# A change to a kernel

A Trainium2 kernel in Tile. Each change is traced through the code before it is run; then its result is given, and at the end why.

## The inputs

From the reference program:

~~~python
D_MODEL = 1024
BATCH = 1
SEQ = 256
DEPTH = 2
CTX_LEN = 256
GRID_W = 64
HEAD_DIM = 64
N_Q_HEADS = 4
N_KV_HEADS = 2
Q_PER_KV = N_Q_HEADS // N_KV_HEADS
Q_W = N_Q_HEADS * HEAD_DIM
KV_W = N_KV_HEADS * HEAD_DIM
FOURIER_GROUPS = 4
FOURIER_GROUP_W = 64
F_W = FOURIER_GROUPS * FOURIER_GROUP_W
N_BRANCH = 4
BRANCH_W = 256
IN_W = 3 * (Q_W + 2 * KV_W) + F_W + N_BRANCH * D_MODEL
Q_BLOCK = 128
WINDOW = 128
NA_KH_MAX = 8
NA_KW = 16
ROPE_THETA = 10000.0
N_EXPERTS = 16
EXPERT_FF = 1024
EC_CAPACITY = 2
N_MOD = 6
DN_ALPHA = (2 * DEPTH) ** 0.25
DN_BETA = (8 * DEPTH) ** -0.25
LN_EPS = 1e-6
RMS_EPS = 1e-6
NEG_INF = -1e30
kernel_name = "hybrid_gated_mixers_ec_moe_dit"
_drawn_inputs = setup_inputs
def setup_inputs(seed: int = 0) -> dict:
    key = jax.random.key(seed)
    ks = jax.random.split(key, 22)
    L, D, E, F = DEPTH, D_MODEL, N_EXPERTS, EXPERT_FF
    def nrm(k, shape, s):
        return jax.random.normal(k, shape, jnp.float32) * s
    return {
        "x": nrm(ks[0], (BATCH, SEQ, D), 1.0),
        "c": nrm(ks[1], (BATCH, D), 1.0),
        "ctx": nrm(ks[2], (BATCH, CTX_LEN, D), 1.0),
        "c_ctx": nrm(ks[3], (D,), 1.0),
        "w_mod": nrm(ks[4], (L, D, N_MOD * D), 0.5 * D ** -0.5),
        "b_mod": nrm(ks[5], (L, N_MOD * D), 0.02),
        "w_in": nrm(ks[6], (L, D, IN_W), D ** -0.5),
        "qk_gain": 1.0 + nrm(ks[7], (L, 2, HEAD_DIM), 0.1),
        "sink_logit": nrm(ks[8], (L, N_Q_HEADS), 0.5),
        "na_rpb": nrm(ks[9], (L, N_Q_HEADS, 2 * NA_KH_MAX - 1, 2 * NA_KW - 1), 0.5),
        "w_branch": nrm(ks[10], (L, N_BRANCH, BRANCH_W, D), DN_BETA * BRANCH_W ** -0.5),
        "w_out": nrm(ks[11], (L, D, D), DN_BETA * D ** -0.5),
        "ln1_g": 1.0 + nrm(ks[12], (L, D), 0.1),
        "ln1_b": nrm(ks[13], (L, D), 0.02),
        "w_router": nrm(ks[14], (L, D, E), D ** -0.5),
        "w_gate": nrm(ks[15], (L, E, D, F), D ** -0.5),
        "w_up": nrm(ks[16], (L, E, D, F), D ** -0.5),
        "w_down": nrm(ks[17], (L, E, F, D), DN_BETA * F ** -0.5),
        "ln2_g": 1.0 + nrm(ks[18], (L, D), 0.1),
        "ln2_b": nrm(ks[19], (L, D), 0.02),
    }
def setup_inputs(seed=0):
    import zlib
    import numpy as np
    out = dict(_drawn_inputs(seed))
    spreads = {}
    factors = {'ctx': 8.0,
     'c_ctx': 4.642,
     'b_mod': 8.0,
     'qk_gain': 8.0,
     'sink_logit': 171.72,
     'na_rpb': 8.0}
    for name, (base, spread) in spreads.items():
        noise = np.random.default_rng([zlib.crc32(name.encode()), seed]).standard_normal(out[name].shape)
        drawn = base * np.exp(spread * noise) if base else spread * noise
        out[name] = __import__('jax').numpy.asarray(drawn.astype(out[name].dtype))
    for name, factor in factors.items():
        out[name] = (out[name] * factor).astype(out[name].dtype)
    return out
~~~

## The kernel

This version passes the check below. Parts that the changes do not touch are left out, as marked.

~~~python
import math
from collections import deque
from contextlib import ExitStack, contextmanager
import concourse.bass as bass
import concourse.tile as tile
from concourse import mybir
from concourse._compat import with_exitstack
F32 = mybir.dt.float32
F32R = mybir.dt.float32r
AF = mybir.ActivationFunctionType
OP = mybir.AluOpType
AX = mybir.AxisListType.X
PSUM = bass.MemoryType.PSUM
D = 1024
S = 256
L = 2
NE = 16
CAP = 32
FF = 1024
NA = 2 * 8 - 1
NB = 2 * 16 - 1
ALPHA = (2 * L) ** 0.25
EPS = 1e-6
GATE0 = 1792
MIX = {"a": (0, 512), "f": (512, 256), "c": (768, 512), "d": (1280, 512)}
BR = {"a": 0, "f": 1, "c": 2, "d": 3}
CONST_COLS = {}
# ... lines 28 to 32 left out
N_CONST = _o
# ... lines 34 to 75 left out
def trunk(ctx: ExitStack, tc: tile.TileContext, x, c, ctx_in, c_ctx, w_mod, b_mod, w_in, qk_gain,
# ... lines 77 to 79 left out
    V, A, G, T = nc.vector, nc.scalar, nc.gpsimd, nc.tensor
    ctx.enter_context(tc.manual_schedule(engines={mybir.EngineType.SP, mybir.EngineType.Pool}))
    one = ctx.enter_context(tc.tile_pool(name="one", bufs=1))
    pool = ctx.enter_context(tc.tile_pool(name="pool", bufs=1))
    psum = ctx.enter_context(tc.tile_pool(name="psum", bufs=1, space=PSUM))
    N_RAW, N_W8, N_T2 = 4, 7, 7
    N4 = {"b4": 10, "p": 2, "pt": 2}
    def raw_t(shape):
        return pool.tile(shape, F32, name="raw", tag="raw", bufs=N_RAW)
    def w8(shape, dt=F32):
        return pool.tile(shape, dt, name="w8", tag="w8", bufs=N_W8)
    def b4(shape, tag="b4", dt=F32):
        return pool.tile(shape, dt, name=tag, tag=tag, bufs=N4[tag])
    def big(shape, tag, dt=F32):
        return pool.tile(shape, dt, name=tag, tag=tag, bufs=1)
    def t2(shape, dt=F32):
        return pool.tile(shape, dt, name="t2", tag="t2", bufs=N_T2)
    def st(shape, dt=F32):
        return pool.tile(shape, dt, name="st", tag="st", bufs=11)
    def ps_mm(shape=(128, 512)):
        return psum.tile(list(shape), F32, name="mm", tag="mm", bufs=4)
    def ps_t(shape=(128, 512)):
        return psum.tile(list(shape), F32, name="pt", tag="pt", bufs=2)
    def ps_s():
        return psum.tile([128, 2, 512], F32, name="ps", tag="ps", bufs=1)
    def bcast_row(ap, n):
        return bass.AP(tensor=ap.tensor, offset=ap.offset, ap=[[0, 128], [1, n]])
    idsel = one.tile([128, 144], F32, name="idsel")
# ... lines 108 to 112 left out
    cst = one.tile([128, N_CONST], F32, name="cst")
    def const(n):
        a, b = CONST_COLS[n]
        return cst[:, a:b]
# ... lines 117 to 120 left out
    ones = one.tile([128, 128], F32, name="ones")
    V.memset(ones, 1.0)
    neg_half = one.tile([128, 8], F32, name="nhalf")
    V.memset(neg_half, -0.5)
    c_st = one.tile([128, 8, 38], F32, name="c_st")
    V.memset(c_st, 0.0)
    bT, modT, lnT = [], [], []
    for l in range(L):
        bT.append(one.tile([128, 48], F32, name=f"bT{l}"))
        modT.append(one.tile([128, 12, 4, 2], F32, name=f"modT{l}"))
        lnT.append(one.tile([128, 4, 8], F32, name=f"lnT{l}"))
    affp = one.tile([128, 2, 2, NE], F32, name="affp")
    def load_bias(l):
        bsrc = t2([48, 128])
        G.dma_start(bsrc, b_mod[l].rearrange("(k p) -> k p", p=128))
        p = ps_t([128, 48])
        T.transpose(p, bsrc, ident[0:48, 0:48])
        V.tensor_copy(bT[l], p)
        lsrc = t2([32, 128])
        for n, v in enumerate((ln1_g, ln1_b, ln2_g, ln2_b)):
            G.dma_start(lsrc[8 * n:8 * n + 8], v[l].rearrange("(k p) -> k p", p=128))
        p = ps_t([128, 32])
        T.transpose(p, lsrc, ident[0:32, 0:32])
        V.tensor_copy(lnT[l].rearrange("p n k -> p (n k)"), p)
    def silu_c():
        e = t2([16, 128])
        A.activation(e, csrc, AF.Exp, scale=-1.0)
        V.tensor_scalar(e, e, 1.0, None, op0=OP.add)
        V.reciprocal(e, e)
        V.tensor_mul(e, e, csrc)
        p = ps_t([128, 2, 8])
        T.transpose(p.rearrange("p j k -> p (j k)"), e, ident[0:16, 0:16])
        V.tensor_copy(c_st[:, :, 6:8].rearrange("p k j -> p j k"), p)
    RAW = {}
    def mod_raw(l, ch):
        out_ = []
        for hf in range(2):
            def go(t, hf=hf):
                nc.sync.dma_start(t, w_mod[l, hf * 512:hf * 512 + 512, ch * 512:ch * 512 + 512]
                                  .rearrange("(k p) n -> p k n", p=128))
            out_.append((("mod", l, ch, hf), [128, 4, 512], go))
        return out_
# ... lines 163 to 177 left out
    def mod_acc(l, ch):
        q, grp = ch % 4, ch // 4
        if (l, "acc") not in mrows:
            mrows[l, "acc"] = ps_mm()
        p = mrows[l, "acc"]
        for r in range(2):
            for g in range(4):
                kt = 4 * r + g
                T.matmul(p[g * 32:g * 32 + 32, :], c_st[:, kt, 6 - 2 * q:38 - 2 * q], RAW["mod", l, ch, r][:, g, :],
                         start=q == 0 and r == 0, stop=q == 3 and r == 1)
    def mod_fin(l, grp):
        mrows[l, grp] = t2([128, 512])
        A.activation(mrows[l, grp], mrows[l, "acc"], AF.Copy)
        mod_tr(l, grp)
    def mod_tr(l, grp):
        p = ps_t([128, 4, 8])
        for g in range(4):
            T.matmul(p[:, g], mrows[l, grp][:, g * 128:g * 128 + 128], sel[:, 0:8], start=True, stop=True)
        mt = modT[l][:, 4 * grp:4 * grp + 4]
        V.tensor_tensor(mt, p.rearrange("p g (q j) -> p q g j", j=2),
                        bT[l][:, grp * 16:grp * 16 + 16].rearrange("p (q g) -> p q g", g=4).unsqueeze(3)
                        .to_broadcast([128, 4, 4, 2]), op=OP.add)
        for ch in (2, 3, 8, 9):
            if ch // 4 == grp:
                V.tensor_scalar(modT[l][:, ch], modT[l][:, ch], 1.0, None, op0=OP.add)
    AB = {}
    def affine(l, half):
        ab = one.tile([128, 2, 8, 2], F32, name=f"ab{l}{half}")
        sh, sc_ = (modT[l][:, 2 * m:2 * m + 2].rearrange("p c g j -> p (c g) j") for m in (3 * half, 3 * half + 1))
        if l == 0 and half == 0:
            V.tensor_copy(ab[:, 0], sc_)
            V.tensor_copy(ab[:, 1], sh)
        else:
            g_, b_ = (lnT[l][:, 0], lnT[l][:, 1]) if half else (lnT[l - 1][:, 2], lnT[l - 1][:, 3])
            V.tensor_tensor(ab[:, 0], sc_, g_.unsqueeze(2).to_broadcast([128, 8, 2]), op=OP.mult)
            V.tensor_tensor(ab[:, 1], sc_, b_.unsqueeze(2).to_broadcast([128, 8, 2]), op=OP.mult)
            V.tensor_tensor(ab[:, 1], ab[:, 1], sh, op=OP.add)
        AB[l, half] = ab
    def mod_a(l, half, kt, j):
        return AB[l, half][:, 0, kt, j:j + 1]
    def mod_b(l, half, kt, j):
        return AB[l, half][:, 1, kt, j:j + 1]
    gbc = {}
    def g_bcast(l, m, j):
        t = b4([128, D])
        gbc[l, m, j] = t
        for n in range(2):
            p = ps_mm()
            for g in range(4):
                T.matmul(p[:, g * 128:g * 128 + 128],
                         modT[l][:, 2 * m + n, g, j:j + 1].to_broadcast([128, 128]), ident,
                         start=True, stop=True)
            A.activation(t[:, n * 512:n * 512 + 512], p, AF.Copy)
    def in_raw(l, m):
# ... lines 232 to 234 left out
            def go(t):
                nc.sync.dma_start(t, w_in[l, :, c0:c0 + n].rearrange("(k p) n -> p k n", p=128))
            return [(("in", l, m, 0), [128, 8, 256], go)]
        for hf in range(2):
            def go(t, hf=hf):
                nc.sync.dma_start(t, w_in[l, hf * 512:hf * 512 + 512, c0:c0 + n]
                                  .rearrange("(k p) n -> p k n", p=128))
            res.append((("in", l, m, hf), [128, 4, 512], go))
        return res
    def gate_raw(l, i, dp):
        c0 = GATE0 + i * D + dp * 256
        def go(t):
            nc.sync.dma_start(t, w_in[l, :, c0:c0 + 256].rearrange("(k p) n -> p k n", p=128))
        return (("gate", l, i, dp), [128, 8, 256], go)
    def wb_raw(l, i):
        def go(t):
            nc.sync.dma_start(t, w_branch[l, i].rearrange("(k p) n -> p k n", p=128))
        return (("wb", l, i), [128, 2, D], go)
    def wo_raw(l, n, hf):
        def go(t):
            nc.sync.dma_start(t, w_out[l, hf * 512:hf * 512 + 512, n * 512:n * 512 + 512]
                              .rearrange("(k p) n -> p k n", p=128))
        return (("wo", l, n, hf), [128, 4, 512], go)
    def ex_raw(l, e, kind, q):
        w = {"g": w_gate, "u": w_up, "d": w_down}[kind]
        rows = w[l, e, q * 256:q * 256 + 256, :].rearrange("(k p) n -> p k n", p=128)
        def go(t):
            if isinstance(t, list):
                for k in range(2):
                    nc.sync.dma_start(t[k], rows[:, k])
            else:
                nc.sync.dma_start(t, rows)
        return (("ex", l, e, kind, q), [128, 2, D], go)
    def ex_w(l, e, kind, k):
        t = RAW["ex", l, e, kind, k // 2]
        return t[k % 2] if isinstance(t, list) else t[:, k % 2]
    def load_h():
        st_["h"] = []
        for t in range(4):
            h = b4([128, D], "pt" if t % 2 else "p")
            src = x[0] if t < 2 else ctx_in[0]
            nc.sync.dma_start(h, src[(t % 2) * 128:(t % 2) * 128 + 128, :])
            st_["h"].append(h)
    events = []
    def ev(fn, raws=(), lead=None):
        events.append((fn, list(raws)))
    split_done = {}
    tail = {}
    @contextmanager
    def inorder(*engines):
        with ExitStack() as es:
            for e in engines:
                if e in tail:
                    es.enter_context(tc.issue_after(tail[e]))
            start = len(nc.cur_bb.bb.instructions)
            yield
        for i in nc.cur_bb.bb.instructions[start:]:
            if i.engine in engines:
                tail[i.engine] = i
    def split(key, src, alloc):
        shape = list(src.shape)
        hi, lo = alloc(shape), alloc(shape)
        with inorder(mybir.EngineType.Activation):
            A.activation(hi, src, AF.Copy)
        V.tensor_tensor(lo, src, hi.bitcast(F32), op=OP.subtract)
        split_done[key] = (hi, lo)
    def ws(shape):
        return b4(shape, dt=F32R)
    def wbs(shape, dt=F32R):
        return pool.tile(shape, dt, name="wbs", tag="wbs", bufs=4)
    st_ = {}
    flags = set()
    def main(fn, *args):
        with inorder(mybir.EngineType.PE):
            return fn(*args)
    def small_loads(l):
        gq = pool.tile([128, 2, 64], F32, name="gq", tag="gq")
        G.dma_start(gq, bass.AP(tensor=qk_gain.tensor, offset=qk_gain.offset + l * 128, ap=[[0, 128], [1, 128]]))
        snk = pool.tile([128, 2, 4], F32, name="snk", tag="snk")
        G.dma_start(snk[:, 0], bass.AP(tensor=sink_logit.tensor, offset=sink_logit.offset + l * 4, ap=[[0, 128], [1, 4]]))
        V.tensor_scalar(snk[:, 1], snk[:, 0], 8.0, None, op0=OP.mult)
        wr = one.tile([128, 25, NE], F32, name="wr", tag="wr")
        end = 8 + 8 * (L - l)
        G.memset(wr[:, end:end + 1], 0.0)
        G.dma_start(wr[:, 0:8], w_router[l].rearrange("(k p) e -> p k e", p=128))
        st_["small"] = {"gq": gq, "snk": snk, "wr": wr}
    def layer(l):
        last = l == L - 1
        NT = 2 if last else 4
        NTOK = NT * 128
        hs = st_.get("h")
        loc = {}
        def ut_alloc():
            loc["uh"] = [w8([128, 4, 512], F32R) for _ in range(2)]
            loc["ul"] = [w8([128, 4, 512], F32R) for _ in range(2)]
# ... lines 330 to 342 left out
        def uh(kt, a, b):
            return loc["uh"][kt // 4][:, kt % 4, a:b]
        def ul(kt, a, b):
            return loc["ul"][kt // 4][:, kt % 4, a:b]
# ... lines 347 to 384 left out
        def post_alloc(m):
            qk[m] = (big([128, 4, 512], "q8", F32R), big([128, 3, 512], "k8", F32R))
            vv[m] = pool.tile([128, 4, 128], F32, name="v", tag="v", bufs=1)
        def rope(src, t, nh):
            b = t2([128, 6, 64])[:, 0:nh]
            cb = cos_t[:, t].unsqueeze(1).to_broadcast([128, nh, 64])
            s4 = src.rearrange("p h (f b d) -> p h f b d", f=2, b=2)
            b4_ = b.rearrange("p h (f b d) -> p h f b d", f=2, b=2)
            sn = sin_t[:, t].rearrange("p (f b d) -> p f b d", f=2, b=2)
            for blk in range(2):
                V.tensor_tensor(b4_[:, :, :, blk], s4[:, :, :, 1 - blk],
                                sn[:, :, blk].unsqueeze(1).to_broadcast([128, nh, 2, 16]), op=OP.mult)
            V.tensor_tensor(src, src, cb, op=OP.mult)
            V.tensor_tensor(src, src, b, op=OP.add)
# ... lines 399 to 453 left out
        def br_alloc(m):
            br[BR[m]] = w8([128, 2, 2, NTOK], F32R)
        def br_out(m, src, kv, ts):
            hi, lo = br[BR[m]][:, 0, kv, ts], br[BR[m]][:, 1, kv, ts]
            A.activation(hi, src, AF.Copy)
            V.tensor_tensor(lo, src, hi.bitcast(F32), op=OP.subtract)
        def scores(m, u):
            qT, kT = qk[m]
            s = ps_s()
            def qk_mm(dst, h, t, k0, k1):
                kv = h // 2
                r = slice(64 * kv, 64 * kv + 64)
                ts = slice(t * 128, t * 128 + 128)
                T.matmul(dst, qT[:, h, ts], kT[:, kv, k0:k1], start=True, stop=False)
                T.matmul(dst, qT[r, h, ts], kT[r, 2, k0:k1], start=False, stop=True)
            nm, rs = st([128, 8]), st([128, 8])
            P = b4([128, 2, 512], "p")
# ... lines 471 to 515 left out
        def p_tr(m, u):
            P = loc["P", m, u]
# ... lines 518 to 557 left out
        def units():
            us = [("lat", t, kv) for t in range(2) for kv in range(2)]
            if not last:
                us += [("ctx", t) for t in (2, 3)]
            return us
        def fourier_a(s):
            g = loc["g"]
            AS = b4([128, 2, 512])
            for ct in range(2):
                p = ps_t()
                for t in range(2):
                    T.matmul(p, g[:, 2 * s + t, ct * 128:ct * 128 + 128], cs_t[:, t], start=t == 0, stop=t == 1)
                (A.activation(AS[:, ct], p, AF.Copy) if ct else V.tensor_copy(AS[:, ct], p))
            loc["as", s] = AS
        def fourier_b(s):
            AS = loc["as", s]
            o = ps_t([128, 2, 256])
            for ct in range(2):
                T.matmul(o[:, ct], const("cc"), AS[:, ct, 0:256], start=True, stop=False)
                T.matmul(o[:, ct], const("sc"), AS[:, ct, 256:512], start=False, stop=True)
            br_out("f", o, slice(0, 2), slice(s * 256, s * 256 + 256))
        mg = {}
        def gate_mm(i, dt):
            hi, lo = split_done["gate", l, i, dt]
            p = ps_mm([128, NTOK])
            n = 0
            for kt in range(8):
                for ww, uu in ((hi, uh), (lo, uh), (hi, ul)):
                    T.matmul(p, ww[:, kt], uu(kt, 0, NTOK), start=n == 0, stop=n == 23)
                    n += 1
            loc["gp"] = p
        def prod_mm(i, dt):
            hi, lo = split_done["wb", l, i, dt // 2]
            o = (dt % 2) * 128
            p = ps_mm([128, NTOK])
            n = 0
            for k in range(2):
                for ww, j in ((hi, 0), (lo, 0), (hi, 1)):
                    T.matmul(p, ww[:, k, o:o + 128], br[i][:, j, k], start=n == 0, stop=n == 5)
                    n += 1
            return p
        def gate_post(i, dt, gp, pp):
            e = t2([128, NTOK])
            A.activation(e, gp, AF.Tanh, scale=0.5)
            q = 1024 // NTOK
            if i == ORDER[0]:
                if dt % q == 0:
                    mg[dt // q] = b4([128, q, NTOK])
                V.scalar_tensor_tensor(mg[dt // q][:, dt % q], e, 1.0, pp, op0=OP.add, op1=OP.mult)
            else:
                V.scalar_tensor_tensor(e, e, 1.0, pp, op0=OP.add, op1=OP.mult)
                m = mg[dt // q][:, dt % q]
                G.tensor_tensor(m, m, e, op=OP.add)
        def merged_split(hf):
            q = 1024 // NTOK
            if hf == 0 or not last:
                loc["m", hf] = w8([128, 8 if last else 4, NTOK], F32R), w8([128, 8 if last else 4, NTOK], F32R)
            for k in range(4):
                dt = 4 * hf + k
                hi, lo = merged(dt)
                src = mg[dt // q][:, dt % q]
                A.activation(hi, src, AF.Copy, scale=0.5)
                V.scalar_tensor_tensor(lo, src, 0.5, hi.bitcast(F32), op0=OP.mult, op1=OP.subtract)
            if hf:
                flags.add(("merged", l))
        def merged(dt):
            return [m[:, dt if last else dt % 4] for m in loc["m", 0 if last else dt // 4]]
        def ln_rows(key, g_, b_):
            t = (b4([128, D]), b4([128, D]))
            G.dma_start(t[0], bcast_row(g_, D))
            G.dma_start(t[1], bcast_row(b_, D))
            loc[key] = t
        def residual(dst, z, key):
            g_, b_ = loc[key]
            V.scalar_tensor_tensor(dst, z, ALPHA, g_, op0=OP.mult, op1=OP.mult)
            V.scalar_tensor_tensor(dst, b_, ALPHA, dst, op0=OP.mult, op1=OP.add)
        def y_mm(n, t):
            p = ps_mm()
            k = 0
            for kt in range(8):
                hi, lo = split_done["wo", l, n, kt // 4]
                mh, ml = merged(kt)
                ts = slice(t * 128, t * 128 + 128)
                for aa, bb in ((mh, hi), (mh, lo), (ml, hi)):
                    T.matmul(p, aa[:, ts], bb[:, kt % 4], start=k == 0, stop=k == 23)
                    k += 1
            return p
        def y_post(n, t, p):
            h = st_["h"][t]
            s = slice(n * 512, n * 512 + 512)
            tmp = wbs([128, 512], F32)
            V.tensor_tensor(tmp, p, gbc[l, 2, t // 2][:, s], op=OP.mult)
            if l == 0:
                V.scalar_tensor_tensor(h[:, s], h[:, s], ALPHA, tmp, op0=OP.mult, op1=OP.add)
            else:
                V.tensor_tensor(h[:, s], h[:, s], tmp, op=OP.add)
            if n == 0:
                loc["bn", t] = st([128, 2, 6])
            V.bn_stats(loc["bn", t][:, n], h[:, s])
        def ln_stats(bn):
            ag = st([128, 4])
            V.bn_aggr(ag[:, 0:2], bn)
            V.tensor_scalar(ag[:, 2:3], ag[:, 1:2], EPS, None, op0=OP.add)
            G.tensor_tensor(ag[:, 3:4], ag[:, 2:3], neg_half[:, 0:1], op=OP.pow)
            return ag[:, 0:1], ag[:, 3:4]
        def normalise(h, bn):
            mu, rstd = ln_stats(bn)
            V.tensor_scalar(h, h, mu, rstd, op0=OP.subtract, op1=OP.mult)
        NS = NT // 2
        def route_weights():
            wr, red = loc["wr"], t2([128, 2, NS, 2, NE])
            for s in range(NS):
                wa = wr[:, 8 + 8 * s:16 + 8 * s]
                sc_, sh = (AB[l, 1][:, i, :, s:s + 1].to_broadcast([128, 8, NE]) for i in range(2))
                V.tensor_tensor(wa, wr[:, 0:8], sc_, op=OP.mult)
                tmp = t2([128, 8, NE])
                V.tensor_tensor(tmp, wr[:, 0:8], sh, op=OP.mult)
                for i, w in enumerate((wa, tmp)):
                    V.tensor_reduce(red[:, 0, s, i], w.rearrange("p k e -> p e k"), axis=AX, op=OP.add)
            p = ps_t([128, NS, 2, NE])
            T.matmul(p, ones, red[:, 0], start=True, stop=True)
            A.activation(red[:, 1, :, 0], p[:, :, 0], AF.Copy, scale=-1.0)
            A.activation(red[:, 1, :, 1], p[:, :, 1], AF.Copy)
            loc["rc"] = red
        def route(t):
            h = st_["h"][t]
            s = t // 2
            mu, rstd = ln_stats(loc["bn", t])
            p = ps_mm([128, 128])
            u = b4([128, 8, 128])
            for hf in range(2):
                pt = ps_t([128, 4, 128])
                for k in range(4):
                    T.transpose(pt[:, k], h[:, (4 * hf + k) * 128:(4 * hf + k) * 128 + 128], ident)
                dst = u[:, 4 * hf:4 * hf + 4]
                (A.activation(dst, pt, AF.Copy) if hf else V.tensor_copy(dst, pt))
            V.tensor_scalar(h, h, mu, rstd, op0=OP.subtract, op1=OP.mult)
            for kt in range(8):
                g, w = kt % 4, 8 + 8 * s + kt
                T.matmul(p[g * 32:g * 32 + 32], loc["wr"][:, w:w + 2].rearrange("p k e -> p (k e)"), u[:, kt],
                         start=kt < 4, stop=kt >= 4)
            part = t2([128, 128])
            A.activation(part, p, AF.Copy)
            lg = ps_t([128, NE])
            T.matmul(lg, part, sel, start=True, stop=True)
            rc = loc["rc"][:, 1, s]
            sm, e, z = st([128, 4]), st([128, NE]), st([128, NE])
            V.scalar_tensor_tensor(z, rc[:, 0], mu, lg, op0=OP.mult, op1=OP.add)
            V.scalar_tensor_tensor(z, z, rstd, rc[:, 1], op0=OP.mult, op1=OP.add)
            V.tensor_reduce(sm[:, 0:1], z, axis=AX, op=OP.max, negate=True)
            A.activation(e, z, AF.Exp, bias=sm[:, 0:1], accum_out=sm[:, 1:2])
            V.reciprocal(sm[:, 2:3], sm[:, 1:2])
            V.tensor_scalar(affp[:, t % 2, s], e, sm[:, 2:3], None, op0=OP.mult)
        def choose_rows(s):
            p = ps_t([NE, 256])
            for t in range(2):
                T.transpose(p[:, t * 128:t * 128 + 128], affp[:, t, s], ident)
            cur = t2([NE, 256])
            V.tensor_copy(cur, p)
            loc["cur", s] = cur
        def choose_top(s):
            cur = loc["cur", s]
            m8 = st([NE, 8])
            for r in range(CAP // 8):
                V.max(m8, cur)
                V.match_replace(cur, m8, cur, -1.0)
            V.tensor_scalar(cur, cur, -1.0, None, op0=OP.is_equal)
        def choose_slots(s):
            cur = loc["cur", s]
            p = ps_t([128, 2, NE])
            for t in range(2):
                T.transpose(p[:, t], cur[:, t * 128:t * 128 + 128], ident[0:NE, 0:NE])
            mk = pool.tile([128, 2, NE], F32, name="mk", tag="mk", bufs=2)
            V.tensor_copy(mk, p)
            p = ps_t([128, 2, NE])
            T.matmul(p[:, 0], const("tri"), mk[:, 0], start=True, stop=True)
            T.matmul(p[:, 1], ones, mk[:, 0], start=True, stop=False)
# ... lines 735 to 737 left out
        W = 32 * NS
        def onehot(gr, s):
            if s == 0:
                loc["oh", gr] = t2([128, NS, 2, 4, 32])
            for t in range(2):
                V.tensor_tensor(loc["oh", gr][:, s, t],
                                loc["mk", s][:, t, 4 * gr:4 * gr + 4].unsqueeze(2).to_broadcast([128, 4, 32]),
                                const("iota").unsqueeze(1).to_broadcast([128, 4, 32]), op=OP.is_equal)
        def gather(gr, s, pr):
            if s == 0 and pr == 0:
                loc["xs", gr] = [b4([128, 4, 4, W]) for g in range(2)]
                loc["rows"] = big([128, NS, 2, 512], "q8")
            xs = loc["xs", gr]
            es = slice(2 * pr, 2 * pr + 2)
            aside = NS == 2 and gr == s == pr == 0
            pg = ps_mm() if gr == 0 and pr == 0 else ps_s()[:, 0]
            for t in range(2):
                for n in range(2):
                    T.matmul(pg[n * 64:n * 64 + 64], loc["oh", gr][:, s, t, es].rearrange("p e c -> p (e c)"),
                             st_["h"][2 * s + t][:, n * 512:n * 512 + 512], start=t == 0, stop=t == 1)
            rows = loc["rows"][:, s, pr]
            if aside:
                A.activation(rows, pg, AF.Copy)
            else:
                V.tensor_copy(rows[:, 0:256], pg[:, 0:256])
                A.activation(rows[:, 256:512], pg[:, 256:512], AF.Copy)
            p = (ps_mm if gr == 0 and pr == 0 else ps_t)([128, 4, 2, 2, 32])
            for q in range(4):
                T.transpose(p[:, q].rearrange("p n e c -> p (n e c)"), rows[:, q * 128:q * 128 + 128], ident)
            for n in range(2):
                for q in range(4):
                    kt = 4 * n + q
                    dst = xs[n][:, q, es, s * 32:s * 32 + 32]
                    if q % 2 or aside:
                        A.activation(dst, p[:, q, n], AF.Identity, scale=mod_a(l, 1, kt, s), bias=mod_b(l, 1, kt, s))
                    else:
                        V.tensor_scalar(dst, p[:, q, n], mod_a(l, 1, kt, s), mod_b(l, 1, kt, s),
                                        op0=OP.mult, op1=OP.add)
        def scat_mat(gr):
            ow = t2([128, NS, 2, 4, 32])
            for s in range(NS):
                for t in range(2):
                    G.tensor_tensor(ow[:, s, t], loc["oh", gr][:, s, t],
                                    affp[:, t, s, 4 * gr:4 * gr + 4].unsqueeze(2).to_broadcast([128, 4, 32]),
                                    op=OP.mult)
            p = ps_t([128, NS, 2, 128])
            for s in range(NS):
                for t in range(2):
                    T.transpose(p[:, s, t], ow[:, s, t].rearrange("p e c -> p (e c)"), ident)
            sm = wbs([128, NS, 2, 128], F32)
            A.activation(sm, p, AF.Copy)
            loc["sm", gr] = sm
            y = big([128, NS, D], "k8")
            loc["y", gr] = [y[:, s] for s in range(NS)]
        moe = {}
        def swiglu(n, pg, pu):
            a = t2([n, 512])
            A.activation(a, pg, AF.Tanh, scale=0.5)
            V.scalar_tensor_tensor(a, a, 1.0, pg, op0=OP.add, op1=OP.mult)
            V.scalar_tensor_tensor(a, a, 0.5, pu, op0=OP.mult, op1=OP.mult)
            return a
        def gu0(e):
            xs = loc["xs", e // 4]
            pg, pu = ps_mm(), ps_mm()
            for kt in range(8):
                for kind, p in (("g", pg), ("u", pu)):
                    w = ex_w(l, e, kind, kt)
                    for fh in range(2):
                        T.matmul(p[fh * 64:fh * 64 + 64], xs[kt // 4][:, kt % 4, e % 4],
                                 w[:, fh * 512:fh * 512 + 512], start=kt == 0, stop=kt == 7)
            return swiglu(128, pg, pu)
# ... lines 809 to 828 left out
        def gu1(e):
            xs = loc["xs", e // 4]
            p = ps_mm()
            for kt in range(8):
                for j, kind in enumerate(("g", "u")):
                    w = ex_w(l, e, kind, kt)
                    for fh in range(2):
                        r = j * 64 + fh * 32
                        T.matmul(p[r:r + 32], xs[kt // 4][:, kt % 4, e % 4],
                                 w[:, fh * 512:fh * 512 + 512], start=kt == 0, stop=kt == 7)
            return swiglu(64, p[0:64], p[64:128])
# ... lines 840 to 856 left out
        def scat(gr):
            for s in range(NS):
                for t in range(2):
                    p = ps_s()
                    for dh in range(2):
                        T.matmul(p[:, dh], loc["sm", gr][:, s, t], loc["y", gr][s][:, dh * 512:dh * 512 + 512],
                                 start=True, stop=True)
                    pv_ = p.rearrange("p a b -> p (a b)")
                    m = moe[2 * s + t]
                    V.tensor_tensor(m, m, pv_, op=OP.add)
        def moe_start(t):
            moe[t] = b4([128, D])
            residual(moe[t], st_["h"][t], "ln1")
# ... lines 870 to 884 left out
        ORDER = (1, 0, 2, 3)
        fill = deque()
        def f_(fn, raws=(), mark=None):
            fill.append((fn, list(raws), mark))
        marks = set()
        def run_fill(n):
            for _ in range(n):
                if fill:
                    fn, raws, mark = fill.popleft()
                    ev(fn, raws)
                    if mark:
                        marks.add(mark)
        def until(mark):
            while mark not in marks:
                run_fill(1)
        def post_fill(m):
            def go(k):
                if k == 0:
                    post_alloc(m)
                    post_norm(m, 0)
                if k:
                    post_vec(m, k - 1)
                    post_tr(m, k - 1)
                if k < 3:
                    post_norm(m, k + 1)
            for k in range(5):
                f_(lambda k=k: go(k))
# ... lines 912 to 915 left out
                def go(k=k):
                    if k == 0:
                        br_alloc(m)
                    if 1 <= k <= n:
                        p_tr(m, us[k - 1])
                    if k >= 2:
                        pv(m, us[k - 2])
                    if k < n:
                        scores(m, us[k])
                f_(go, mark=("br", BR[m]) if k == n + 1 else None)
        if l == 0:
            def start():
                silu_c()
                load_bias(0)
            ev(start)
            for ch in range(4):
                ev(lambda ch=ch: mod_acc(0, ch), mod_raw(0, ch))
                if ch == 2:
                    ev(lambda: None, [(("x",), None, lambda _: load_h())])
            ev(lambda: mod_fin(0, 0))
            ev(lambda: affine(0, 0))
        ev(ut_alloc)
        ahead = set()
        def load_now(r):
            ahead.add(r[0])
            ev(lambda: None, [r])
        if last:
            for r in in_raw(l, "a"):
                load_now(r)
            for ch in range(4, 8):
                ev(lambda ch=ch: mod_acc(l, ch), mod_raw(l, ch))
        for kt in range(8):
# ... lines 948 to 952 left out
        def base():
            ln_rows("ln0", ln2_g[l - 1], ln2_b[l - 1])
            for t in range(2):
                residual(st_["h"][t], st_["h"][t], "ln0")
        modq = deque([(1, ch) for ch in range(8, 12)] if last else [])
        if l == 0:
            for ch in range(4, 12):
                modq.append((0, ch))
            for ch in range(4):
                modq.append((1, ch))
        def filler(dt):
            run_fill(-(-len(fill) // (8 - dt)))
            if modq and (dt == 3 if last else dt % 2 == 0):
                ll, ch = modq.popleft()
                if (ll, ch) == (1, 0):
                    ev(lambda: load_bias(1))
                ev(lambda: mod_mm(ll, ch), mod_raw(ll, ch))
                if ch % 4 == 3:
                    ev(lambda: mod_tr(ll, ch // 4))
        def proj(m):
            rs = {r[0][3]: r for r in in_raw(l, m)}
            n = MIX[m][1]
            def sp(kp):
                key = ("in", l, m, 0 if m == "f" else kp // 2)
                k0 = 2 * kp if m == "f" else 2 * (kp % 2)
                need = [rs[key[3]]] if (kp == 0 or (m != "f" and kp == 2)) and key not in ahead else []
                ev(lambda: split(("in", l, m, kp), RAW[key][:, k0:k0 + 2], ws), need)
            sp(0)
            for kp in range(4):
                if kp < 3:
                    sp(kp + 1)
                ev(lambda kp=kp: main(proj_unit, m, kp))
            if m == "f":
                ev(br_alloc_f)
                for s in range(NS):
                    ev(lambda s=s: fourier_a(s))
                    ev(lambda s=s: fourier_b(s))
# ... lines 990 to 993 left out
        def br_alloc_f():
            br_alloc("f")
        pend = [None]
        def gate(i):
            until(("br", i))
            def sp(dt):
                dp, d2 = divmod(dt, 2)
                r = gate_raw(l, i, dp)
                if dt == 0 and ("wb", l, i) not in ahead:
                    ev(lambda: None, [wb_raw(l, i)])
                ev(lambda: split(("gate", l, i, dt), RAW[r[0]][:, :, d2 * 128:d2 * 128 + 128], ws),
                   [] if d2 else [r])
                if d2 == 0:
                    ev(lambda: split(("wb", l, i, dp), RAW["wb", l, i][:, :, dp * 256:dp * 256 + 256], wbs))
            sp(0)
            for dt in range(8):
                def unit(dt=dt):
                    main(gate_mm, i, dt)
                    pp = main(prod_mm, i, dt)
                    prev, pend[0] = pend[0], (i, dt, loc["gp"], pp)
                    if prev:
                        gate_post(*prev)
                if dt < 7:
                    sp(dt + 1)
                ev(unit)
                filler(dt)
            def flush():
                prev, pend[0] = pend[0], None
                gate_post(*prev)
            ev(flush)
        if last:
            ev(lambda: mod_fin(l, 1))
        proj("a")
        proj("f")
        gate(1)
        if last:
            ev(base)
        proj("c")
        gate(0)
        f_(bias_table)
        proj("d")
        gate(2)
        gate(3)
        while fill:
            run_fill(1)
        if l == 0:
            ev(load_h)
        def prep():
            for j in range(NS):
                g_bcast(l, 2, j)
            affine(l, 1)
            route_weights()
        ev(prep)
        ev(lambda: merged_split(0))
        def sp_wo(n, hf):
            r = wo_raw(l, n, hf)
            tiles = [lambda sh: w8(sh, F32R), lambda sh: big(sh, "wbr", F32R) if hf else w8(sh, F32R)]
            ev(lambda: split(r[0], RAW[r[0]], lambda sh: tiles.pop(0)(sh)), [r])
        for hf in range(2):
            sp_wo(0, hf)
        ev(lambda: merged_split(1))
        yp = [None]
        def y_done(n, t, p):
            y_post(n, t, p)
            if n == 1:
                route(t)
        for n in range(2):
            for t in range(NT):
                def unit(n=n, t=t):
                    p = main(y_mm, n, t)
                    prev, yp[0] = yp[0], (n, t, p)
                    if prev:
                        y_done(*prev)
                    if t == 3 and n == 1:
                        choose_rows(0)
                        choose_top(0)
                ev(unit)
                if n == 0 and t == NT - 1:
                    for hf in range(2):
                        sp_wo(1, hf)
        def y_last():
            y_done(*yp[0])
            choose_rows(NS - 1)
            choose_top(NS - 1)
            if NS == 2:
                choose_slots(0)
                onehot(0, 0)
                gather(0, 0, 0)
            choose_slots(NS - 1)
            onehot(0, NS - 1)
            gather(0, NS - 1, 0)
        ev(y_last)
        def moe_prep():
            for j in range(NS):
                g_bcast(l, 5, j)
            ln_rows("ln1", ln1_g[l], ln1_b[l])
            for t in range(NT):
                moe_start(t)
        gu, down = (gu1, down1) if last else (gu0, down0)
        for e in range(NE):
            gus = [ex_raw(l, e, k, q) for q in range(4) for k in ("g", "u")]
# ... lines 1095 to 1097 left out
            def s1(e=e, box=box):
                box["a"] = gu(e)
            ev(s1, gus)
            if e == 0:
                for s in range(NS):
                    ev(lambda s=s: gather(0, s, 1))
                ev(lambda: scat_mat(0))
                ev(moe_prep)
            if e == 2 and not last:
                ev(lambda: small_loads(l + 1))
            if e % 4 == 0 and e:
                ev(lambda gr=gr: scat(gr - 1))
            if 0 < e % 4 <= NS and e < 12:
                ev(lambda gr=gr, s=e % 4 - 1: onehot(gr + 1, s))
                for pr in range(2):
                    ev(lambda gr=gr, s=e % 4 - 1, pr=pr: gather(gr + 1, s, pr))
                if e % 4 == NS:
                    ev(lambda gr=gr: scat_mat(gr + 1))
            def s2(e=e, box=box):
                down(e, box["a"])
            ev(s2, ds)
        if last:
            ev(lambda: ln_rows("ln2", ln2_g[l], ln2_b[l]))
        ev(lambda: scat(3))
        for t in range(NT):
            ev(lambda t=t: moe_end(t))
        def finish():
            st_["h"] = [moe[t] for t in range(NT)]
            if not last:
                affine(l + 1, 0)
        ev(finish)
    for l in range(L):
        layer(l)
    LEAD = 16
    flat = [(j, r) for j, (fn, rs) in enumerate(events) for r in rs]
    ring = ["raw"] * N_RAW + ["wbr"] + ["w8"] * N_W8
    first = (["k8", "b4", "b4"], ["k8", "b4"])
    pos, used, n_ex = 0, 0, 0
    for j, (fn, rs) in enumerate(events):
        used += len(rs)
        while pos < min(len(flat), used + LEAD):
            key, shape, go = flat[pos][1]
            if shape is None:
                go(None)
            elif key[0] == "ex":
                lx = key[1]
                tag = first[lx][n_ex] if n_ex < len(first[lx]) else ring[(n_ex - len(first[lx])) % len(ring)]
                if ("merged", lx) not in flags or tag in ("w8", "wbr") and ("wo", lx, 1, 1) not in split_done:
                    break
                n_ex += 1
                RAW[key] = (raw_t(shape) if tag == "raw" else w8(shape) if tag == "w8"
                            else [b4([128, D]), b4([128, D])] if tag == "b4" else big(shape, tag))
                go(RAW[key])
            else:
                n_ex = 0
                RAW[key] = big(shape, "wbr") if key[0] == "wb" else raw_t(shape)
                go(RAW[key])
            pos += 1
        fn()
_INS = ['x', 'c', 'ctx', 'c_ctx', 'w_mod', 'b_mod', 'w_in', 'qk_gain', 'sink_logit', 'na_rpb', 'w_branch',
        'w_out', 'ln1_g', 'ln1_b', 'w_router', 'w_gate', 'w_up', 'w_down', 'ln2_g', 'ln2_b']
_OUTS = [((1, 256, 1024), 'float32')]
def kernel(**inputs):
# ... lines 1161 to 1168 left out
    for name, a in [(n, _np.ascontiguousarray(inputs[n])) for n in _INS] + [("consts", tables), ("eye", eye)]:
        arrays[f"in_{name}_dram"] = a
        args.append(nc.dram_tensor(f"in_{name}_dram", a.shape, _mybir.dt.from_np(a.dtype), kind="ExternalInput").ap())
    for i, (shape, dtype) in enumerate(_OUTS):
        dt = _mybir.dt.from_np(_np.dtype(dtype))
        args.append(nc.dram_tensor(f"out_{i}_dram", shape, dt, kind="ExternalOutput").ap())
    with _tile.TileContext(nc) as tc:
        trunk(tc, *args)
    r = _run(nc, [arrays], core_ids=[0])
    got = tuple(r.results[0][f"out_{i}_dram"] for i in range(len(_OUTS)))
    return got[0]
~~~

## The check

Each version is built for the chip and then run in the instruction-level simulator with its race detector on. The run must end, and the outputs must be finite and agree with the reference within bounds. A version can fail by a data race, a semaphore race, a deadlock, NaN or inf, wrong values, a read of memory that it has not written, or a refusal by the build. The simulator fills memory that was never written with NaN and refuses most reads of bytes that still belong to an earlier tile. Tile gives a tile its slot at its first write; tiles of one tag take their slots in the order in which the code first writes them, while other ready work may be reordered; a deadlock over slots is found when the kernel is built. The race detector takes semaphore waits and drains, with what follows from them, as order. Queue order serves between TensorE's matmuls and transposes, except in the row-tile case below; on another engine it does not order a compute instruction's write after an earlier compute instruction's read, whatever the distance. It also counts as data races, when nothing orders them, two engines on one PSUM bank and 32-partition quadrant, reads included; two matmuls from different row tiles of one tiling mode into one bank and quadrant; and two Pool instructions in which different Q7 cores both read or both write the same 16 partitions, the cores being counted from each operand's start partition. A wait on an engine's compute instruction covers its earlier compute instructions. Most reads of SBUF or PSUM bytes last written under another tensor's name are refused, padding included.

## Change 1, to the kernel above

~~~diff
--- before.py
+++ after.py
@@ -608,17 +608,17 @@
                 V.scalar_tensor_tensor(e, e, 1.0, pp, op0=OP.add, op1=OP.mult)
                 m = mg[dt // q][:, dt % q]
                 G.tensor_tensor(m, m, e, op=OP.add)
-        def merged_split(hf):
+        def merged_split(dt):
             q = 1024 // NTOK
-            if hf == 0 or not last:
-                loc["m", hf] = w8([128, 8 if last else 4, NTOK], F32R), w8([128, 8 if last else 4, NTOK], F32R)
-            for k in range(4):
-                dt = 4 * hf + k
-                hi, lo = merged(dt)
-                src = mg[dt // q][:, dt % q]
-                A.activation(hi, src, AF.Copy, scale=0.5)
-                V.scalar_tensor_tensor(lo, src, 0.5, hi.bitcast(F32), op0=OP.mult, op1=OP.subtract)
-            if hf:
+            if dt == 0:
+                loc["m", 0] = [big([128, 8 if last else 4, NTOK], k, F32R) for k in ("q8", "k8")]
+            if dt == 4 and not last:
+                loc["m", 1] = [w8([128, 4, NTOK], F32R) for _ in range(2)]
+            hi, lo = merged(dt)
+            src = mg[dt // q][:, dt % q]
+            A.activation(hi, src, AF.Copy, scale=0.5)
+            V.scalar_tensor_tensor(lo, src, 0.5, hi.bitcast(F32), op0=OP.mult, op1=OP.subtract)
+            if dt == 7:
                 flags.add(("merged", l))
         def merged(dt):
             return [m[:, dt if last else dt % 4] for m in loc["m", 0 if last else dt // 4]]
@@ -631,11 +631,22 @@
             g_, b_ = loc[key]
             V.scalar_tensor_tensor(dst, z, ALPHA, g_, op0=OP.mult, op1=OP.mult)
             V.scalar_tensor_tensor(dst, b_, ALPHA, dst, op0=OP.mult, op1=OP.add)
-        def y_mm(n, t):
+        yacc = []
+        def y0_mm(kt):
+            if kt == 0:
+                p = ps_s()
+                yacc.extend([p[:, 0], p[:, 1]] + [ps_t() for _ in range(NT - 2)])
+            hi, lo = split_done["wo", l, 0, kt]
+            mh, ml = merged(kt)
+            for t in range(NT):
+                ts = slice(t * 128, t * 128 + 128)
+                for i, (aa, bb) in enumerate(((mh, hi), (mh, lo), (ml, hi))):
+                    T.matmul(yacc[t], aa[:, ts], bb, start=kt == 0 and i == 0, stop=kt == 7 and i == 2)
+        def y1_mm(t):
             p = ps_mm()
             k = 0
             for kt in range(8):
-                hi, lo = split_done["wo", l, n, kt // 4]
+                hi, lo = split_done["wo", l, 1, kt // 4]
                 mh, ml = merged(kt)
                 ts = slice(t * 128, t * 128 + 128)
                 for aa, bb in ((mh, hi), (mh, lo), (ml, hi)):
@@ -746,7 +757,6 @@
         def gather(gr, s, pr):
             if s == 0 and pr == 0:
                 loc["xs", gr] = [b4([128, 4, 4, W]) for g in range(2)]
-                loc["rows"] = big([128, NS, 2, 512], "q8")
             xs = loc["xs", gr]
             es = slice(2 * pr, 2 * pr + 2)
             aside = NS == 2 and gr == s == pr == 0
@@ -755,7 +765,7 @@
                 for n in range(2):
                     T.matmul(pg[n * 64:n * 64 + 64], loc["oh", gr][:, s, t, es].rearrange("p e c -> p (e c)"),
                              st_["h"][2 * s + t][:, n * 512:n * 512 + 512], start=t == 0, stop=t == 1)
-            rows = loc["rows"][:, s, pr]
+            rows = t2([128, 512])
             if aside:
                 A.activation(rows, pg, AF.Copy)
             else:
@@ -962,7 +972,7 @@
                 modq.append((1, ch))
         def filler(dt):
             run_fill(-(-len(fill) // (8 - dt)))
-            if modq and (dt == 3 if last else dt % 2 == 0):
+            if modq and (dt in (2, 5) if last else dt % 2 == 0):
                 ll, ch = modq.popleft()
                 if (ll, ch) == (1, 0):
                     ev(lambda: load_bias(1))
@@ -1005,6 +1015,11 @@
                    [] if d2 else [r])
                 if d2 == 0:
                     ev(lambda: split(("wb", l, i, dp), RAW["wb", l, i][:, :, dp * 256:dp * 256 + 256], wbs))
+            end = i == ORDER[-1]
+            def sp_wo0(kt):
+                r = wo_raw(l, 0, kt // 4)
+                ev(lambda: split(("wo", l, 0, kt), RAW[r[0]][:, kt % 4], lambda sh: t2(sh, F32R)),
+                   [] if kt % 4 else [r])
             sp(0)
             for dt in range(8):
                 def unit(dt=dt):
@@ -1013,6 +1028,13 @@
                     prev, pend[0] = pend[0], (i, dt, loc["gp"], pp)
                     if prev:
                         gate_post(*prev)
+                        if end:
+                            merged_split(dt - 1)
+                            main(y0_mm, dt - 1)
+                if end and dt == 2 and l == 0:
+                    ev(load_h)
+                if end:
+                    sp_wo0(dt)
                 if dt < 7:
                     sp(dt + 1)
                 ev(unit)
@@ -1020,6 +1042,8 @@
             def flush():
                 prev, pend[0] = pend[0], None
                 gate_post(*prev)
+                if end:
+                    merged_split(7)
             ev(flush)
         if last:
             ev(lambda: mod_fin(l, 1))
@@ -1036,41 +1060,36 @@
         gate(3)
         while fill:
             run_fill(1)
-        if l == 0:
-            ev(load_h)
         def prep():
             for j in range(NS):
                 g_bcast(l, 2, j)
             affine(l, 1)
             route_weights()
         ev(prep)
-        ev(lambda: merged_split(0))
-        def sp_wo(n, hf):
-            r = wo_raw(l, n, hf)
-            tiles = [lambda sh: w8(sh, F32R), lambda sh: big(sh, "wbr", F32R) if hf else w8(sh, F32R)]
-            ev(lambda: split(r[0], RAW[r[0]], lambda sh: tiles.pop(0)(sh)), [r])
-        for hf in range(2):
-            sp_wo(0, hf)
-        ev(lambda: merged_split(1))
+        def sp_wo1(hf):
+            r = wo_raw(l, 1, hf)
+            ev(lambda: split(r[0], RAW[r[0]], lambda sh: w8(sh, F32R)), [r])
+        def y0_end():
+            main(y0_mm, 7)
+            for t in range(NT):
+                y_post(0, t, yacc[t])
+        sp_wo1(0)
+        ev(y0_end)
+        sp_wo1(1)
         yp = [None]
-        def y_done(n, t, p):
-            y_post(n, t, p)
-            if n == 1:
-                route(t)
-        for n in range(2):
-            for t in range(NT):
-                def unit(n=n, t=t):
-                    p = main(y_mm, n, t)
-                    prev, yp[0] = yp[0], (n, t, p)
-                    if prev:
-                        y_done(*prev)
-                    if t == 3 and n == 1:
-                        choose_rows(0)
-                        choose_top(0)
-                ev(unit)
-                if n == 0 and t == NT - 1:
-                    for hf in range(2):
-                        sp_wo(1, hf)
+        def y_done(t, p):
+            y_post(1, t, p)
+            route(t)
+        for t in range(NT):
+            def unit(t=t):
+                p = main(y1_mm, t)
+                prev, yp[0] = yp[0], (t, p)
+                if prev:
+                    y_done(*prev)
+                if t == 3:
+                    choose_rows(0)
+                    choose_top(0)
+            ev(unit)
         def y_last():
             y_done(*yp[0])
             choose_rows(NS - 1)
@@ -1131,7 +1150,8 @@
     LEAD = 16
     flat = [(j, r) for j, (fn, rs) in enumerate(events) for r in rs]
     ring = ["raw"] * N_RAW + ["wbr"] + ["w8"] * N_W8
-    first = (["k8", "b4", "b4"], ["k8", "b4"])
+    order = [["raw"] * N_RAW + ["b4"] * 3 + ["wbr"] + ["w8"] * N_W8 + ["k8", "q8"]] * 2
+    ring = ["raw"] * N_RAW + ["wbr"] + ["w8"] * N_W8 + ["q8"]
     pos, used, n_ex = 0, 0, 0
     for j, (fn, rs) in enumerate(events):
         used += len(rs)
@@ -1141,8 +1161,8 @@
                 go(None)
             elif key[0] == "ex":
                 lx = key[1]
-                tag = first[lx][n_ex] if n_ex < len(first[lx]) else ring[(n_ex - len(first[lx])) % len(ring)]
-                if ("merged", lx) not in flags or tag in ("w8", "wbr") and ("wo", lx, 1, 1) not in split_done:
+                tag = order[lx][n_ex] if n_ex < len(order[lx]) else ring[(n_ex - len(order[lx])) % len(ring)]
+                if tag != "raw" and (("merged", lx) not in flags or ("wo", lx, 1, 1) not in split_done):
                     break
                 n_ex += 1
                 RAW[key] = (raw_t(shape) if tag == "raw" else w8(shape) if tag == "w8"
~~~

### Trace

1. The hunks in order.
- `merged_split(dt)` now runs per dt. `loc["m",0]` goes into tags q8 and k8; `loc["m",1]` (layer 0 only) takes two w8.
- `y0_mm(kt)` accumulates the n=0 half of y in `yacc`: the two banks of `ps_s` plus NT-2 `ps_t`. `y1_mm(t)` is the old form for n=1.
- `gather` takes `rows` from t2 instead of q8.
- `filler` in the last layer fires at dt 2 and 5.
- `gate(3)` gains `sp_wo0(dt)` (two t2 F32R [128,512] per dt), `load_h` at dt 2 for layer 0, `merged_split(dt-1)` and `y0_mm(dt-1)`. `flush` adds `merged_split(7)`.
- The block after the gates becomes prep, `sp_wo1(0)`, `y0_end`, `sp_wo1(1)`, y1 units.
- Expert weight slots follow `order` (4 raw, 3 b4, wbr, 7 w8, k8, q8), then a ring of 13 that includes q8. Raw-tagged expert loads may precede the merged flag.

2. Indices of the pipelined part. `pend[0]` is None after each flush, so in gate(3) unit 0 has no prev. Unit 1 runs `gate_post(3,0)`, `merged_split(0)`, `y0_mm(0)`; unit 4 handles dt 3; unit 7 handles 6. `flush` does 7, and `y0_end` calls `y0_mm(7)`. `sp_wo0(dt)` precedes unit dt, so `split_done["wo",l,0,dt-1]` exists. Start is at kt 0, i 0; stop at kt 7, i 2. Each accumulator receives 24 matmuls, with one start.

3. Merged layout. Layer 0: `merged(3)` is `loc["m",0][:,3]`; `merged(4)` is `loc["m",1][:,0]`, allocated at dt 4 before use. Layer 1: [128,8,256], index dt. Both are 8 KiB per partition, which the old q8 [128,4,512] and k8 y [128,2,1024] already needed. The source `mg` is complete because branch 3 is the last in `ORDER`, and the G add is earlier in the code, so Tile tracks it.

4. Are q8 and k8 free? Their prior holders are qT and kT of mixer d. `until(("br", i))` with i=3 makes sure that all of that attention has been emitted first, so the new first write only waits for its reads.

5. w8 at dt 4, layer 0: uh 2, ul 2 and br d 1 are still read, five live, plus m1's two, seven of seven. Branches 1, 0 and 2 were consumed by their gates. After gate(3), five return; the wo1 splits take four. That closes.

6. t2, seven slots. Per dt: hi, lo, then e. At unit dt the live ones are hi/lo of dt-1 and dt, plus e: five. Does a held mod row add to that? Layer 0's modq has 12 entries at four per gate, empty before gate(3). Layer 1's has four at two per gate, empty after gate(0). `mod_mm` is left out, but it is not called in gate(3). In prep: hi7, lo7, red, tmp. In `y_last`: two cur, oh, rows, perhaps red. Under seven.

7. PSUM. Layer 0's `yacc` holds the ps pair and both pt slots until `y_post(0,…)`. `route_weights` in prep wants a `ps_t` before that in code. Could it stop `y0_mm(7)`? Its matmul is not inside `main`, so `tail[PE]` remains at main work and `y0_mm(7)` does not depend on it. `y_post` needs gbc, which uses `ps_mm`, not pt. The pt slot then returns and route_weights runs before `route`. No cycle. No other ps or pt user sits between `y0_mm(0)` and prep, since the fill is drained. Each `yacc[t]` owns its own bank, so one start never clears another's written bits, which the Trainium skill ties to a whole bank per quadrant.

8. `load_h` and the SP queue. SP is manually scheduled, in code order. At the load_h event, `used` covers gate dp1; 16 ahead reaches dp2, wo01, dp3, wo10, wo11, ex0 to ex3, then breaks at ex4 (b4). So the h DMAs follow ex3, which needs a fourth raw slot, hence wo11 consumed. Does the wo11 split wait for h? It needs w8 slots freed by `gate_mm(7)` and `prod_mm(7)`, and its ACT copy follows earlier splits, whose t2 slots come from y0_mm of small kt. None reads h. The V subtract comes after `y_post(0)` in code, but the Vector engine is not manually scheduled and y_post is not ready; no shared tag forces the order. Not a cycle.

9. The p and pt tags for h (two each) are free once attention d is done; h is read first in `y_post(0,t)`, after load_h. The first load's rows were read only by the opening transposes.

10. b4, ten slots. Layer 0: gbc 2 and ex 6 leave two for route's u, which rotates; then xs 2 after gbc drops. moe_prep follows `gu(0)`, which frees ex4 to ex6. Layer 1: h 2, gbc 1, ex 6, u 1 make ten; xs takes its two after gbc and u go. The moe_prep order then fits: moe 4, gbc 2, xs 2, ln rows 2 make ten.

11. k8 at ex15. Taking four `ds` (that line is left out), expert 1's gu holds ex12 to ex19, and ex15 is written in code before y's first write in `down(0)`. So y waits for `gu(1)`. Does `gu(1)` wait for `down(0)`? It reads xs of group 0 and the weights, and takes two of four `ps_mm`; ex17 to ex19 use raws freed by `gu(0)`. `down0` and `down1` are left out, so how many mm slots they hold is not visible; on the printed lines there is no cycle. Later ring slots hold no k8.

12. q8 in the ring: its holder after merged is only an expert tile, as rows moved away; layer 1's `post_alloc` comes later in code. wbr: the branch-3 raw is consumed in gate(3), and wo no longer uses it.

13. Operands. t2 F32R [128,512] as moving operand is one bank wide. hi/lo are produced by ACT and DVE as F32R, as in other splits. The `rows` tile is written whole before its four transposes. `y1_mm` reads `split_done["wo",l,1,kt//4]` with [:,kt%4], matching the [128,4,512] split. `("wo",lx,1,1)` is still set, by `sp_wo1(1)`, so expert loading resumes.

14. Engine order. `merged_split`'s writes, y0_mm's reads and the yacc reads all go through tiles, so Tile supplies waits. Pool gains no instruction except by position; its `m` adds precede route's pow and depend on nothing later.

15. Weighing: no printed line yields a race, a wrong index or an uncovered read. The riskiest new access is y's k8 slot behind ex15, likely closed, as `gu(1)`'s matmuls read only xs and weights; next is the h load behind ex3, closed by the wo11 split not reading h. A slot deadlock is the residual possibility, through hidden lines. The forecast is that the version passes.

Verdict before the run: it passes the check (chance of passing: 79 in 100).

### Result

The version passed the check.

## Why change 1 passed

A near version deadlocked:

~~~text
DeadlockException: Deadlock detected!
Tile b4_9113 (needed by I-9125, InstActivation from kernel.py::693) is waiting for a slot of tag 'b4' (without tag= or offset=, a tile's tag is its name) of pool 'pool' (bufs=10); all of that tag's slots are held by b4_4275, b4_4278, b4_8948, b4_8949, b4_8952, b4_8953, b4_8956, b4_8957, b4_8960, b4_8961.
Tile raw_9247 (needed by I-9248, InstDMACopy from kernel.py::266) is waiting for a slot of tag 'raw' (without tag= or offset=, a tile's tag is its name) of pool 'pool' (bufs=4); all of that tag's slots are held by raw_8964, raw_8966, raw_8968, raw_8970.
[cut]
~~~

From that version to this one (the hunks that bear on the fault; 8 others are left out):

~~~diff
--- before.py
+++ after.py
@@ -1130,6 +1150,7 @@
     LEAD = 16
     flat = [(j, r) for j, (fn, rs) in enumerate(events) for r in rs]
-    ring = ["raw"] * N_RAW + ["wbr", "q8"] + ["w8"] * N_W8
-    first = (["k8","b4","b4"], ["k8","b4","b4","b4","b4"])
+    ring = ["raw"] * N_RAW + ["wbr"] + ["w8"] * N_W8
+    order = [["raw"] * N_RAW + ["b4"] * 3 + ["wbr"] + ["w8"] * N_W8 + ["k8", "q8"]] * 2
+    ring = ["raw"] * N_RAW + ["wbr"] + ["w8"] * N_W8 + ["q8"]
     pos, used, n_ex = 0, 0, 0
     for j, (fn, rs) in enumerate(events):
@@ -1141,6 +1162,6 @@
             elif key[0] == "ex":
                 lx = key[1]
-                tag = first[lx][n_ex] if n_ex < len(first[lx]) else ring[(n_ex - len(first[lx])) % len(ring)]
-                if ("merged", lx) not in flags or tag in ("w8", "wbr") and ("wo", lx, 1, 1) not in split_done:
+                tag = order[lx][n_ex] if n_ex < len(order[lx]) else ring[(n_ex - len(order[lx])) % len(ring)]
+                if tag != "raw" and (("merged", lx) not in flags or ("wo", lx, 1, 1) not in split_done):
                     break
                 n_ex += 1
~~~

The easiest place to break is tag "b4", ten slots. In layer 1, `route`'s `u = b4([128, 8, 128])` comes in the code after the prefetched expert weights. Those weights release their tiles only when `gu(0)` has read `xs`. `xs` comes from `gather`, which needs the selection made from `route`'s results.

The version keeps room through `["b4"] * 3` in `order`: three loads of two tiles each are 6, with 2 h tiles, 1 gbc and 1 u, ten in all. Once gbc and u are released, two slots serve `xs`.

The near version's layer 1 list was `["k8","b4","b4","b4","b4"]`: four loads, 8 tiles. Its message shows the ten holders: 8948/8949, 8952/8953, 8956/8957 and 8960/8961 are those pairs, and 4275 and 4278 are likely the two h tiles left by layer 0's `moe`. The waiting `InstActivation` is likely the copy into `u`. The raw wait follows: 8964 to 8970 are the next four expert weights, loads six to nine; the first three are held for `gu(0)`, which takes eight loads, and the fourth for work that comes after it.

The rule, that a tag's slots go in code order and a full tag whose holders depend on the waiter deadlocks, comes from the stated build rules and the message. The kernel before the change was protected by one b4 load in layer 1's `first`.

On a chip. No chip run of this version is shown, and a pass in the simulator leaves that open.

The trace in hindsight. Step 10 decided it: it counts layer 1 as h 2, gbc 1, ex 6, u 1, ten of ten, and lets `xs` follow gbc and u. Step 15 ranks the k8 slot as riskiest, while the near run broke on the b4 budget that step 10 closes. Step 11 rests on left-out `down0` and `down1` and on an unseen `ds` list; step 6 rests partly on `mod_mm`, step 9 on the hidden attention and transpose lines. The pass settles their slot doubts for this build, as it does step 8's h load behind ex3.

To carry over. When a prefetch order for weights is changed, add up, per layer, the slots of each tag held until the first consumer, and check that every tile which that consumer's inputs need from the same tag still fits.
